# A change to a kernel

A Trainium2 kernel in raw Bass. Each change is traced through the code before it is run; then its result is given, and at the end why.

## The inputs

From the reference program:

~~~python
D_MODEL = 1024
BATCH = 1
SEQ = 1024
DEPTH = 1
N_BRANCHES = 4
BRANCH_WIDTH = D_MODEL // 4
RMS_EPS = 1e-6
CONV_WIDTH = 4
GLA_HEADS = 4
GLA_DV = BRANCH_WIDTH // GLA_HEADS
GLA_DK = GLA_DV // 2
GLA_RANK = 16
GLA_GATE_NORM = 16.0
GLA_CHUNK = 64
GLA_QK_W = GLA_HEADS * GLA_DK
GLA_V_W = GLA_HEADS * GLA_DV
LRU_WIDTH = BRANCH_WIDTH
LRU_BLOCKS = 4
LRU_C = 8.0
DIFF_HEADS = 4
DIFF_DV = BRANCH_WIDTH // DIFF_HEADS
DIFF_DH = DIFF_DV // 2
DIFF_QK_W = DIFF_HEADS * 2 * DIFF_DH
DIFF_V_W = DIFF_HEADS * DIFF_DV
Q_BLOCK = 128
GDN_HEADS = 4
GDN_DK = BRANCH_WIDTH // GDN_HEADS
GDN_DV = BRANCH_WIDTH // GDN_HEADS
GDN_CHUNK = 64
GDN_QK_W = GDN_HEADS * GDN_DK
GDN_V_W = GDN_HEADS * GDN_DV
IN_SPLITS = (GLA_QK_W, GLA_QK_W, GLA_V_W, GLA_V_W, 2 * GLA_RANK,
             LRU_WIDTH, LRU_WIDTH,
             DIFF_QK_W, DIFF_QK_W, DIFF_V_W,
             2 * GDN_QK_W + GDN_V_W, GDN_V_W, 4 * GDN_HEADS)
D_IN = sum(IN_SPLITS)
MEM_LEN = 256
XATTN_HEADS = 4
TOP_K = 2
~~~

The reference program's inputs, by name, type and shape:

~~~text
x: float32 [1, 1024, 1024]
mem: float32 [1, 256, 1024]
mix_norm: float32 [1, 1024]
w_in: float32 [1, 1024, 3120]
gla_lr_up: float32 [1, 2, 16, 128]
gla_lr_bias: float32 [1, 2, 128]
gla_norm: float32 [1, 64]
lru_conv_w: float32 [1, 4, 256]
lru_conv_b: float32 [1, 256]
lru_w_a: float32 [1, 2, 4, 64, 64]
lru_b_a: float32 [1, 2, 256]
lru_w_x: float32 [1, 2, 4, 64, 64]
lru_b_x: float32 [1, 2, 256]
lru_lambda: float32 [1, 2, 256]
diff_lq1: float32 [1, 32]
diff_lk1: float32 [1, 32]
diff_lq2: float32 [1, 32]
diff_lk2: float32 [1, 32]
diff_norm: float32 [1, 64]
gdn_conv_w: float32 [1, 4, 768]
gdn_a_log: float32 [1, 2, 4]
gdn_dt_bias: float32 [1, 2, 4]
gdn_norm: float32 [1, 64]
merge_w: float32 [1, 4, 1024, 1024]
merge_b: float32 [1, 4, 1024]
branch_up: float32 [1, 4, 256, 1024]
mix_out: float32 [1, 1024, 1024]
xattn_norm: float32 [1, 1024]
mem_norm: float32 [1, 1024]
xattn_wq: float32 [1, 1024, 1024]
xattn_wkv: float32 [1, 1024, 2048]
xattn_wo: float32 [1, 1024, 1024]
moe_norm: float32 [1, 1024]
moe_w_group: float32 [1, 1024, 4]
moe_b_group: float32 [1, 4]
moe_w_expert: float32 [1, 1024, 32]
moe_b_expert: float32 [1, 32]
moe_w1: float32 [1, 32, 1024, 512]
moe_w3: float32 [1, 32, 1024, 512]
moe_w2: float32 [1, 32, 512, 1024]
final_norm: float32 [1024]
~~~

## The kernel

This version passes the check below. Parts that the changes do not touch are left out, as marked.

~~~python
import math
from contextlib import ExitStack
import concourse.bass as bass
from concourse import mybir
P = 128
T = 1024
D = 1024
KT = D // P
TT = T // P
NH = 4
WS = 256.0
GSCALE = 1 / 16
# ... lines 13 to 19 stand in the diff
NG = 4
GE = NE // NG
DE = D // 2
# ... lines 23 to 44 left out
C_LBA = 44
C_LBX = 48
# ... lines 47 to 58 left out
    def mark(self, *key):
        self.n += 1
        assert key not in self.found, (self.name, key)
        self.found[key] = self.n
        return self.sem, 1
    def at(self, *key):
        if self.known is None:
            return self.sem, 1
        return self.sem, self.known[self.name][key]
    def last(self):
        return self.sem, self.n
def plan_panels(A):
# ... lines 71 to 73 left out
    def add(name, parts, groups):
        nk = max(k0 + s.shape[1] for s, k0, c0 in parts)
# ... lines 76 to 79 left out
    def tm(name):
        return [(name, tp) for tp in range(TT // 2)]
    def proj(name, col, groups):
        add(name, [(w_in[:, :, col:col + 256], 0, 0)], groups)
    def merge(i):
        mw = kview(A["merge_w"][i])
# ... lines 86 to 92 stand in the diff
            if (i, q) == (3, 0):
                add("late3", [(up[:, :, 128 * j:128 * j + 256], j - EARLY[0], 0) for j in EARLY[::2]],
                    [("up", 3, j, half) for j in EARLY for half in range(2)])
    def early(*qs):
        for q in qs:
            add(f"early{q}", [(kview(A["merge_w"][3])[:, :, q * 256:q * 256 + 256], 0, 0)],
                [("gate", 3, 2 * q + jt, half) for jt in range(2) for half in range(2)])
# ... lines 100 to 130 left out
def plan_schedule(panels):
    order = []
    at = [0]
# ... lines 134 to 136 left out
    def dense(*names, between=()):
        parts = []
        for n in names:
            i = index[n]
            assert i == at[0], (n, panels[at[0]]["name"])
            at[0] += 1
            groups = panels[i]["groups"]
            total = sum(parts_of(k) for k in groups)
            chunks = panels[i + 1]["nk"] // 2 if i + 1 < len(panels) else 0
            made = p = 0
            for g, kind in enumerate(groups):
                for part in range(parts_of(kind)):
                    steps = []
                    while made < chunks and made * total * 3 <= p * chunks * 4:
                        steps.append(("conv", i + 1, made))
                        made += 1
                    steps.append(("mm", i, g, part))
                    p += 1
                    if part == parts_of(kind) - 1:
                        steps.append(("evac", i, g))
                    steps.extend(("merged_pair", tile, h) for tile, h in PAIRS_AT.get(kind[1:] + (part,) if kind[0] == "gate" else None, []))
                    parts.append(steps)
            parts[-1].extend(("conv", i + 1, j) for j in range(made, chunks))
        for step in between:
            if step is not None:
                order.append(step)
            elif parts:
                order.extend(parts.pop(0))
        for steps in parts:
            order.extend(steps)
    merge = lambda i: [f"merge{i}{q}" for q in range(4)] if i != 3 else ["merge30", "late3"] + [f"merge3{q}" for q in LATE[1:]]
# ... lines 168 to 187 left out
    diff = []
    for u in range(NH * TT):
        more = u + 1 < NH * TT
        diff += [("diff_qk", u + 1)] * more + [("diff_tr", u, 0), ("diff_tr", u, 1)] + [("diff_exp", u + 1)] * more + [None]
        if u % TT == 1 and 2 <= u // TT + 1 < NH:
            diff += [("diff_stack", u // TT + 1)]
        diff += [None] + [("diff_comb", u + 1)] * more + [("diff_pv", u)] + [None] * (u % 2)
    dense(*merge(0), between=diff)
    gdn = [("fin", "diff")] + [None] * 8 + [("gdn_scal",)] + [None] * 2 + [("fin_tr", "diff")] + [None] * 2 + [("gdn_gam",)] + [None] * 2 + [("gdn_rows",)] + [None] * 2
# ... lines 197 to 209 stand in the diff
    gdn += [("gdn_back", 0)] + [None] * 6 + [("gdn_load_inv", 0), ("gdn_load_inv", 1), ("gdn_read", 1)] + [None] * 7
# ... lines 211 to 226 stand in the diff
    late += [None] * (64 - late.count(None)) + [("norm_stats", "x1", TT), None, ("norm_rows", "x1"), None]
    for tt in range(TT):
        late += [("norm_tile", "x1", tt)] + [None] * 3
    late += [None] * (64 + 32 + 18 - late.count(None))
    last = 2 * NH - 1
# ... lines 232 to 234 left out
    dense(*[f"mix{q}" for q in range(4)], *[f"wk{q}" for q in range(4)], *[f"wv{q}" for q in range(4)],
# ... lines 236 to 244 left out
def build(nc, A, out, known):
# ... lines 246 to 255 left out
    kind_of = [k for p in panels for k in p["groups"]]
    with ExitStack() as ctx:
        def sem(name):
            return ctx.enter_context(nc.semaphore(name))
        def counter(name):
            if name not in counters:
                counters[name] = Counter(sem(name), name, known)
            return counters[name]
        SB = ctx.enter_context(nc.sbuf_tensor("arena", [P, 52992], F32))
        PS = ctx.enter_context(nc.psum_tensor("psum", [P, 8, 512], F32))
        def f32(off, *shape):
            n = 1
            for s in shape:
                n *= s
            v = SB[:, off:off + n]
            if len(shape) == 2:
                v = v.rearrange("p (a b) -> p a b", b=shape[1])
            if len(shape) == 3:
                v = v.rearrange("p (a b c) -> p a b c", b=shape[1], c=shape[2])
            return v
# ... lines 276 to 285 left out
        at = [0]
# ... lines 287 to 289 left out
        ident, inc_f, inc_b, st_f, st_b, ones, bd64 = (f32(take(P), P) for _ in range(7))
# ... lines 291 to 295 left out
        H = (f16(take(4096), KT, T), f16(take(4096), KT, T))
# ... lines 297 to 303 left out
        SG_OFF = take(2048)
        SG = [f32(SG_OFF + 512 * s, 512) for s in range(4)]
        gain_row = f32(SG_OFF, D)
        BR = take(0)
        BR_N = 52992 - BR
        X = f32(BR + 8192, TT, D)
        MP = (f16(BR, KT, T), f16(BR + 4096, KT, T))
# ... lines 311 to 324 left out
        half_b = scol(32)
# ... lines 326 to 328 left out
        MEM = f32(YP_OFF, 2, D)
# ... lines 330 to 333 left out
        XO = XQ
        XP = [f32(YP_OFF + 1024 * s, 4, 256) for s in range(2)]
        XPT = [(f16(YP_OFF + 2048 + 1024 * s, 2, 512), f16(YP_OFF + 2560 + 1024 * s, 2, 512)) for s in range(2)]
        o = BR
        LXP = SB[:, o:o + 2056].rearrange("p (a b) -> p a b", b=1028)
        LU = f32(o + 2056, 2, T)
        LG_ = f32(o + 4104, 2, T)
# ... lines 341 to 343 left out
        GQK = f32(BR, 2, T)
# ... lines 345 to 355 left out
        GLRT = f32(BR + 16384, T)
# ... lines 357 to 359 left out
        DQT = (f16(BR, 2, T), f16(BR + 1024, 2, T))
        DKT = (f16(BR + 2048, 2, T), f16(BR + 3072, 2, T))
# ... lines 362 to 364 left out
        DS = [f32(BR + 12032 + 2048 * s, 2, T) for s in range(2)]
# ... lines 366 to 382 left out
        UN = BR + 11776
        LQ_OFF = (UN, YP_OFF + 2048)
        LQ = [f32(o, 2048) for o in LQ_OFF]
        NLT = [[f32(o + 1024 * d, NH, P) for d in range(2)] for o in LQ_OFF]
# ... lines 387 to 393 stand in the diff
        NU = [f32(o, 32, 32) for o in INV_OFF]
        NUT = [f32(o + 1024, 32, 32) for o in INV_OFF]
        RAW = [SB[:, o:o + 2056].rearrange("p (a b) -> p a b", b=1028) for o in (UN, BR + 8184)]
# ... lines 397 to 403 stand in the diff
        n_beta = scol(64)
        n_la = scol(64)
# ... lines 406 to 412 left out
        GAS = n_gas.rearrange("p (d c h) -> p d c h", d=2, c=TT)
# ... lines 414 to 482 left out
        def bc(ap, *shape):
            return ap.broadcast_to(list(shape))
        def heads(ap):
            return bc(ap.unsqueeze(2), P, NH, 64)
        def over(ap, n=NH):
            return bc(ap.unsqueeze(1), P, n, P)
        def products(kind, panel):
# ... lines 490 to 516 left out
            src = H2 if name == "wq" else H
# ... lines 518 to 534 left out
        late = [n for n, k in enumerate(kind_of) if k[:2] == ("up", 3) and k[2] in EARLY]
        def bank_of(n):
            return PS[:, 2 + late.index(n) % 6 if n in late else n % 2, :]
        def bank_user(n):
            if n in late:
                return late[late.index(n) - 6] if late.index(n) >= 6 else -1
# ... lines 541 to 547 stand in the diff
        def added(n):
            return counter("pool_merge" if kind_of[n][1] == 0 else "vec_merge").at(n)
        def gate_of(n):
            return g_of[("gate",) + kind_of[n][1:]]
        def up_of(n):
            return g_of[("up",) + kind_of[n][1:]]
        early = [n for n in gates if kind_of[n][1] == 3 and kind_of[n][2] in EARLY]
        def early_gate(kind):
            return f32(BR + 4096 * kind[3] + 512 * kind[2], 512)
# ... lines 557 to 565 left out
        lq_out = [sem(f"gdn_lq_out{s}") for s in range(2)]
        lq_in = [sem(f"gdn_lq_in{s}") for s in range(2)]
        rows_out = sem("gdn_rows_out")
        gam_in = [sem(f"gdn_gam_in{s}") for s in range(2)]
        eg_in = sem("gdn_eg_in")
        diag_out = [sem(f"gdn_diag_out{b}") for b in range(2)]
        diag_in = [sem(f"gdn_diag_in{b}") for b in range(2)]
        inv_out = [sem(f"gdn_inv_out{b}") for b in range(2)]
# ... lines 574 to 590 left out
        def after(eng, semaphore, value):
            if not (isinstance(value, int) and value <= 0):
                eng.wait_ge(semaphore, value)
# ... lines 594 to 630 left out
        def _(pe):
            for step in schedule:
# ... lines 633 to 816 left out
                elif what == "gdn_tm":
# ... lines 818 to 820 left out
                    if s != "nq":
                        pe.wait_ge(*(v.at("norm", "nk") if s == "nk" else a.at("silu", "nv")))
                        for j in range(4):
                            pe.wait_ge(*(a.at("ln", "nk", j) if s == "nk" else a.at("tm", "nk", j)))
                            for cc in range(2):
                                for t in range(2):
                                    c = 2 * j + cc
                                    tr = nc.tensor.transpose(PS[:, 2 + j, cc * 256 + t * P:cc * 256 + t * P + P],
# ... lines 829 to 840 left out
                    nc.tensor.transpose(PS[0:64, 6, 256:384], n_gas, ident).then_inc(*counter("pe_gdn").mark("rows"))
                elif what == "gdn_a":
                    i, part = step[1:]
                    s = i % 2
                    q, v, a, po = (counter(f"{e}_gdn") for e in ("pe", "vec", "act", "pool"))
                    for d in range(2):
                        c = i if d == 0 else TT - 1 - i
                        cs = slice(c * P, c * P + P)
                        B0, B1, B2 = (PS[:, 2 + 3 * d + b, :].rearrange("p (h n) -> p h n", h=NH) for b in range(3))
                        if part == 1:
                            if i == 0 and d == 0:
                                pe.wait_ge(*counter("act_gdnp").at("tm", "nv", 3))
# ... lines 853 to 860 stand in the diff
                                    mm = nc.tensor.matmul(bank[:, t, :], NK[hp, t % 2, cs], (NK if t < 2 else NQ)[hp, t % 2, cs],
# ... lines 862 to 872 stand in the diff
                    q, v, a, po = (counter(f"{e}_gdn") for e in ("pe", "vec", "act", "pool"))
                    for d in range(2):
                        c = i if d == 0 else TT - 1 - i
                        B0, B1, B2 = (PS[:, 2 + 3 * d + b, :].rearrange("p (h n) -> p h n", h=NH) for b in range(3))
                        if part == 0:
                            if i:
                                pe.wait_ge(*v.at("vn", i - 1, d))
# ... lines 880 to 886 stand in the diff
                            else:
                                pe.wait_ge(*v.at("z", i, d, 5))
                            for h in range(NH):
                                for rows_y, cols_y in OFF32[d] if part == 0 else (OFF[d],):
                                    mm = nc.tensor.matmul(B0[rows_y, h, cols_y], NLT[s][d][cols_y, h, rows_y], NX[d][cols_y, h, cols_y],
# ... lines 892 to 1089 left out
        def _(sp):
            for step in schedule:
# ... lines 1092 to 1110 left out
                elif step[0] == "diff_stack":
                    h = step[1]
                    if h == 0:
                        sp.wait_ge(*counter("vec_evac").at(g_of["dk", 1, 1]))
                        sp.wait_ge(*counter("vec_fin").at("y", 0))
# ... lines 1116 to 1118 left out
                    for m in range(2):
                        rows_of = slice(64 * (h % 2) + 32 * m, 64 * (h % 2) + 32 * m + 32)
                        for j in range(4):
                            to = slice(32 * j, 32 * j + 32)
# ... lines 1123 to 1129 stand in the diff
                        sp.dma_start(early_gate(kind_of[n]), A["early_gates"][m]).then_inc(gate_in, 16)
                elif step[0] == "x_again":
                    tt = step[1]
                    if tt == 0:
                        sp.wait_ge(*counter("pe_fin").at("tr", "gdn", 1))
                        sp.wait_ge(*counter("vec_fin").at("y", 3))
                    sp.dma_start(X[:, tt, :], A["x"][tt * P:tt * P + P, :]).then_inc(x_again, 16)
                elif step[0] == "mem_again":
# ... lines 1138 to 1186 left out
        def _(act):
            S = nc.scalar
            for step in schedule:
                what = step[0]
                if what == "conv":
# ... lines 1192 to 1197 left out
                    S.activation(W[i % 2][0][:, 2 * j:2 * j + 2, 0:wide], LAND[c % NLAND][:, :, 0:wide],
                                 ACT.Copy, scale=WS).then_inc(*act_hi.mark(c))
                elif what == "evac":
                    i, g = step[1:]
                    n = gid[i, g]
                    kind = kind_of[n]
                    name = kind[0]
                    bank = bank_of(n)
# ... lines 1206 to 1212 stand in the diff
                        elif gate_no[n] >= 2:
                            act.wait_ge(*counter("vec_evac").at(up_of(gates[gate_no[n] - 2])))
                        if n == g_of["gate", 1, 0, 0]:
                            act.wait_ge(par_in, 16 * N_PAR)
                            S.activation(half_b, cols[:, C_MERGEB:C_MERGEB + 32], ACT.Copy, scale=0.5).then_inc(*counter("act_bias").mark("half"))
                            act.wait_ge(*counter("act_bias").at("half"))
                        S.activation(SG[gate_no[n] % 2], bank, ACT.Tanh, scale=0.5 / WS,
                                     bias=half_b[:, 8 * kind[1] + kind[2]:8 * kind[1] + kind[2] + 1]).then_inc(*e.mark(n))
                        if n in early:
                            act.wait_ge(*e.at(n))
                            S.dma_start(A["early_gates"][early.index(n)], SG[slot]).then_inc(gate_out[slot], 16)
                    elif name in ("wk", "wv", "wq"):
# ... lines 1225 to 1228 left out
                        if name == "wq":
                            dst = XQ[0][:, kind[1], kind[2] * 512:kind[2] * 512 + 512]
                            src = bank
                        else:
                            src = bank.rearrange("p (a b) -> p a b", a=2)
# ... lines 1234 to 1247 left out
                    elif name != "up":
# ... lines 1249 to 1251 left out
                        elif name == "nba":
                            dst, src = NBA_, bank[:, 0:P]
                        elif name == "glr":
                            dst, src = GLRT[0:32, kind[2] * 512:kind[2] * 512 + 512], bank[0:32, :]
                        elif name in ("lx", "nq", "nk", "nv"):
                            base = LXP if name == "lx" else RAW_OF[name]
                            dst, src = base[:, kind[1], 2 + kind[2] * 512:2 + kind[2] * 512 + 512], bank
                        else:
                            base = {"lg": LG_, "gqk": GQK, "dq": DQT[0], "dk": DKT[0]}[name]
                            dst, src = base[:, kind[1], kind[2] * 512:kind[2] * 512 + 512], bank
                        if name == "lx" and g == 2:
                            act.wait_ge(*counter("pe_norm").at("x", "tr", TT - 1))
                        if g == 0:
# ... lines 1265 to 1270 left out
                            elif name == "nq":
                                act.wait_ge(*counter("pe_diff").at("tr", NH * TT - 1, 1))
                            elif name == "nk":
                                act.wait_ge(*counter("pe_fin").at("tr", "diff", 1))
                                act.wait_ge(*counter("vec_fin").at("y", 2))
# ... lines 1276 to 1283 stand in the diff
                    a = counter("act_norm")
                    act.wait_ge(*counter("pe_norm").at("x2", "tr", tt))
                    if tt >= 2:
                        act.wait_ge(*counter("pe_route").at("logits", tt - 2))
                    for b in range(2):
                        S.activation(XT2[tt % 2][0][:, 4 * b:4 * b + 4, :], PS[:, 2 + 2 * (tt % 2) + b, :].rearrange("p (k n) -> p k n", k=4),
                                     ACT.Copy).then_inc(*a.mark("x2", "hi", tt, b))
# ... lines 1291 to 1522 left out
                elif what == "gdn_scal":
# ... lines 1524 to 1530 left out
                    S.activation(n_al, rows[:, R_ALOG:R_ALOG + 8], ACT.Exp).then_inc(*a.mark("al"))
                elif what == "gdn_gam":
                    a, v = counter("act_gdnp"), counter("vec_gdnp")
                    act.wait_ge(*counter("pe_gdn").at("gam"))
                    S.activation(n_eg, PS[:, 6, 0:192], ACT.Exp).then_inc(*a.mark("eg"))
                elif what == "gdn_rows":
                    a = counter("act_gdnp")
                    act.wait_ge(*counter("pe_gdn").at("rows"))
                    S.activation(GROWS[:, 0, :], PS[0:64, 6, 256:384], ACT.Copy).then_inc(*a.mark("rows"))
# ... lines 1540 to 1576 stand in the diff
                    for d in range(2):
                        c = i if d == 0 else TT - 1 - i
                        if part == 0:
# ... lines 1580 to 1583 left out
                            for u in range(2):
                                r0 = 32 * d + 4 * c + 2 * u
# ... lines 1586 to 1603 left out
                elif what == "gdn_out":
                    i = step[1]
                    act.wait_ge(*counter("vec_gdn").at("qt", i, 1))
                    S.dma_start(A["gdn_lq"][i], LQ[i % 2]).then_inc(lq_out[i % 2], 16)
                elif what == "gdn_ship":
                    b = step[1]
                    act.wait_ge(*counter("act_gdn").at("diag", 4 * b + 3, 1, 3))
                    S.dma_start(A["gdn_diag"][b].rearrange("u (p c) -> p u c", c=32), GDIAG[b]).then_inc(diag_out[b], 16)
                elif what == "gdn_read":
                    b = step[1]
                    act.wait_ge(diag_out[b], 16)
# ... lines 1615 to 1621 stand in the diff
                    for n, m in enumerate((NU[b], NUT[b])):
                        S.dma_start(A["gdn_inv"][b, n].rearrange("u (b f) -> (u b) f", b=4), m.rearrange("p r c -> p (r c)")).then_inc(inv_out[b], 16)
                elif what == "gdn_load":
                    i = step[1]
                    s = i % 2
# ... lines 1627 to 1633 stand in the diff
                    S.dma_start(LQ[s], A["gdn_lq"][i]).then_inc(lq_in[s], 16)
                elif what == "gdn_load_inv":
                    i = step[1]
                    s = i % 2
                    act.wait_ge(inv_out[i // 4], 32)
# ... lines 1639 to 1646 stand in the diff
                    cs = slice(0, T) if h == 2 else slice(512 * h, 512 * h + 512)
                    if (k, h) == (KT - 1, 1):
                        S.preload_act_table_set(LN_EXP)
                    act.wait_ge(*counter("vec_merge").at(g_of["up", 3, k, min(h, 1)]))
                    S.activation(MP[0][:, k, cs], merged[:, k, cs], ACT.Copy, scale=0.5 / WS).then_inc(*a.mark("merged", k, h))
                    if (k, h) == (KT - 1, 1):
                        act.wait_ge(*counter("vec_evac").at(g_of["up", 3, KT - 1, 1]))
                        S.dma_start(gain_row, A["gains"][1].partition_broadcast(P)).then_inc(gain_in, 16)
# ... lines 1655 to 1760 left out
        def _(dve):
# ... lines 1762 to 1781 left out
            for step in schedule:
# ... lines 1783 to 1785 left out
                elif what == "conv":
# ... lines 1787 to 1790 left out
                    V.scalar_tensor_tensor(W[i % 2][1][:, 2 * j:2 * j + 2, 0:wide], LAND[c % NLAND][:, :, 0:wide], WS,
                                           W[i % 2][0][:, 2 * j:2 * j + 2, 0:wide], ALU.mult, ALU.subtract)\
                        .then_inc(*vec_lo.mark(c))
                elif what == "evac":
                    i, g = step[1:]
                    n = gid[i, g]
                    kind = kind_of[n]
                    name = kind[0]
                    bank = bank_of(n)
                    e = counter("vec_evac")
# ... lines 1801 to 1809 stand in the diff
                        dve.wait_ge(*pe_mm.at(n))
                        if not first:
                            dst = SG[2 + add_no[n] % 2]
                            if add_no[n] >= 2:
                                dve.wait_ge(*added(adds[add_no[n] - 2]))
                        V.scalar_tensor_tensor(dst, gate, 1.0, bank, ALU.add, ALU.mult).then_inc(*e.mark(n))
# ... lines 1816 to 1828 left out
                    elif name in ("wk", "wv", "wq", "dq", "dk", "dv"):
                        dve.wait_ge(*counter("act_evac").at(n))
                        if name in ("dq", "dk"):
                            hi, lo = ((DQT if name == "dq" else DKT)[s][:, kind[1], kind[2] * 512:kind[2] * 512 + 512] for s in range(2))
                            src = bank
# ... lines 1834 to 1944 left out
                    V.tensor_tensor(l_s, l_s, l_q, ALU.add).then_inc(*v.mark("sp"))
# ... lines 1946 to 1982 left out
                    V.tensor_tensor(Y[0][1], LHS, Y[0][0], ALU.subtract).then_inc(*counter("vec_fin").mark("y", 1))
# ... lines 1984 to 1996 left out
                    V.scalar_tensor_tensor(TA, TA, 0.0, TB, ALU.max, ALU.add).then_inc(*v.mark("sp", d))
# ... lines 1998 to 2019 left out
                    V.scalar_tensor_tensor(QT_, GQK[:, 0, :], 32 ** -0.5, TB, ALU.mult, ALU.mult).then_inc(*v.mark("qt", d))
# ... lines 2021 to 2066 left out
                        V.scalar_tensor_tensor(o3, o3, f["scale"], bc(gain.unsqueeze(1), P, 32, 64), ALU.mult, ALU.mult)\
# ... lines 2068 to 2162 left out
                        V.tensor_tensor(dst, dst, NSQ, ALU.mult).then_inc(*v.mark("norm", s))
# ... lines 2164 to 2178 left out
                    V.scalar_tensor_tensor(n_t[0], n_t[0], 0.0, n_la, ALU.max, ALU.add).then_inc(*v.mark("sp"))
# ... lines 2180 to 2197 left out
                elif what == "gdn_a":
                    i, part = step[1:]
                    s = i % 2
                    v, a, q, po = (counter(f"{e}_gdn") for e in ("vec", "act", "pe", "pool"))
                    for d in range(2):
                        c = i if d == 0 else TT - 1 - i
                        B1, B2 = (PS[:, 3 + 3 * d + b, :].rearrange("p (h n) -> p h n", h=NH) for b in range(2))
# ... lines 2205 to 2211 stand in the diff
                            BB = PS[:, 3 + 3 * d:5 + 3 * d, :]
                            for u in range(2):
                                dve.wait_ge(*q.at("qk", i, d, u))
                            for n, (of, to) in enumerate((("lt", NLT), ("qt", NQT))):
                                both = to[s][d].rearrange("p (u t) n -> p u (t n)", u=2)
                                V.tensor_tensor(both, BB[:, :, 256 * n:256 * n + 256], both, ALU.mult).then_inc(*v.mark(of, i, d))
                elif what == "gdn_inv":
                    b, first_row, next_row = step[1:]
# ... lines 2220 to 2226 stand in the diff
                        V.tensor_tensor(part, bc(U[:, j + 1:32, j:j + 1], P, n, j), bc(U[:, j:j + 1, 0:j], P, n, j), ALU.mult)\
                            .then_inc(*v.mark("term", b, j))
                        dve.wait_ge(*v.last())
                        V.tensor_tensor(U[:, j + 1:32, 0:j], U[:, j + 1:32, 0:j], part, ALU.subtract).then_inc(*v.mark("row", b, j))
                        dve.wait_ge(*v.last())
                    if next_row == 31:
                        V.tensor_scalar(UT, U.rearrange("p r c -> p c r"), -1.0, None, ALU.mult).then_inc(*v.mark("turned", b))
# ... lines 2234 to 2238 left out
                elif what == "gdn_c":
                    i, part = step[1:]
                    v, a, q, po = (counter(f"{e}_gdn") for e in ("vec", "act", "pe", "pool"))
                    for d in range(2):
                        c = i if d == 0 else TT - 1 - i
                        B0, B1, B2 = (PS[:, 2 + 3 * d + b, :].rearrange("p (h n) -> p h n", h=NH) for b in range(3))
# ... lines 2245 to 2428 left out
                then(V.tensor_copy(IDX[:, NE:NBLK], PS[:, 7, 300:300 + NOV]), "gates")
# ... lines 2430 to 2500 left out
        def _(pool):
# ... lines 2502 to 2534 left out
            for step in schedule:
# ... lines 2536 to 2568 left out
                elif what == "diff_pre":
                    po = counter("pool_diff")
# ... lines 2571 to 2573 left out
                elif what == "mm" and kind_of[gid[step[1], step[2]]] == ("nk", 0, 0) and step[3] == 0:
                    po = counter("pool_gdnp")
# ... lines 2576 to 2578 left out
                elif what == "mm" and kind_of[gid[step[1], step[2]]] == ("nq", 0, 0) and step[3] == 0:
                    po = counter("pool_gdnp")
                    pool.wait_ge(*counter("pe_diff").at("tr", NH * TT - 1, 1))
                    pool.wait_ge(*counter("vec_diff").at("max", NH * TT - 1, 1))
                    G.memset(RAW[0][:, :, 0:2], 0.0).then_inc(*po.mark("pad0"))
                    G.memset(RAW[0][:, :, 2 + T:4 + T], 0.0).then_inc(*po.mark("pad"))
                    for d in range(2):
                        G.memset(NS[d], 0.0).then_inc(*po.mark(*(("s0",) if d else ("s00",))))
                    pool.wait_ge(*po.last())
                elif what == "gdn_a":
# ... lines 2589 to 2599 stand in the diff
                    po, v, q = (counter(f"{e}_gdn") for e in ("pool", "vec", "pe"))
                    def spread(dst, of, d):
                        src = XZC[s][:, 8 * of + 4 * d:8 * of + 4 * d + 4, :]
                        return G.tensor_tensor(dst.rearrange("p h (b c) -> p h b c", b=4), bc(src.unsqueeze(2), P, NH, 4, 32),
                                               bc(blk_of.unsqueeze(1).unsqueeze(3), P, NH, 4, 32), ALU.mult)
                    if part == 0:
# ... lines 2606 to 2612 stand in the diff
                        for d in range(2):
                            c_ = i if d == 0 else TT - 1 - i
                            if i:
                                pool.wait_ge(*v.at("state", i - 1, d))
                            else:
                                pool.wait_ge(diag_out[1], 16)
                            k4 = NKT[:, c_, :].rearrange("p (h n) -> p h n", h=NH)
                            G.tensor_tensor(NKE[d].rearrange("p t (u n) -> p (t u) n", u=2), k4, heads(EG[:, 0, d, c_, :]), ALU.mult)\
# ... lines 2621 to 2623 left out
                elif what == "experts_first":
                    po = counter("pool_route")
# ... lines 2626 to 2663 left out
                    G.tensor_tensor(YG[0][:, tt, :], YG[0][:, tt, :], X[:, tt, :], ALU.add).then_inc(*po.mark("low", tt))
# ... lines 2665 to 2686 left out
        for gate, name in enumerate(("lru_w_a", "lru_w_x")):
# ... lines 2688 to 2696 left out
def kernel(**inputs):
# ... lines 2698 to 2707 left out
    def program(known):
        nc = _bacc.Bacc("TRN2", target_bir_lowering=False, num_devices=1)
        A = {n[3:-5]: nc.dram_tensor(n, v.shape, mybir.dt.from_np(v.dtype), kind="ExternalInput").ap()
             for n, v in arrays.items()}
        out = nc.dram_tensor("out_0_dram", (1, T, D), F32, kind="ExternalOutput").ap()
        A["gdn_lq"] = nc.dram_tensor("gdn_lq", (TT, P, 2048), F32, kind="Internal").ap()
        A["early_gates"] = nc.dram_tensor("early_gates", (2 * len(EARLY), P, 512), F32, kind="Internal").ap()
        A["gdn_rows"] = nc.dram_tensor("gdn_rows", (2, 64, P), F32, kind="Internal").ap()
        A["gdn_diag"] = nc.dram_tensor("gdn_diag", (2, 32, 4096), F32, kind="Internal").ap()
        A["gdn_inv"] = nc.dram_tensor("gdn_inv", (2, 2, 32, 4096), F32, kind="Internal").ap()
        A["xhat"] = nc.dram_tensor("xhat", (T, D), F32, kind="Internal").ap()
        A["yrows"] = nc.dram_tensor("yrows", (NBLK * P, D), F32, kind="Internal").ap()
# ... lines 2720 to 2723 left out
~~~

## The check

Each version is built for the chip and then run in the instruction-level simulator with its race detector on. The run must end, and the outputs must be finite and agree with the reference within bounds. A version can fail by a data race, a semaphore race, a deadlock, NaN or inf, wrong values, a read of memory that it has not written, or a refusal by the build. The simulator fills memory that was never written with NaN and refuses most reads of bytes that still belong to an earlier tile.

## Change 1, to the kernel above

~~~diff
--- before.py
+++ after.py
@@ -13,7 +13,7 @@
 NLAND = 4
 EARLY = (2, 3, 4, 5)
 LATE = (0, 3)
-PAIRS_AT = {(3, 1, 0, 2): [(0, 2)], (3, 6, 0, 1): [(1, 2)], (3, 6, 0, 3): [(2, 2)], (3, 6, 1, 1): [(3, 2)], (3, 6, 1, 3): [(4, 2)],
+PAIRS_AT = {(3, 6, 0, 0): [(0, 2)], (3, 6, 0, 1): [(1, 2)], (3, 6, 0, 3): [(2, 2)], (3, 6, 1, 1): [(3, 2)], (3, 6, 1, 3): [(4, 2)],
             (3, 7, 0, 1): [(5, 2)], (3, 7, 0, 3): [(6, 2)], (3, 7, 1, 2): [(7, 0)]}
 PSCALE = 16.0
 NE = 32
@@ -86,7 +86,9 @@
         up = kview(A["branch_up"][i])
         for q in range(4) if i != 3 else LATE:
             pairs = [[(kind, i, 2 * q + jt, half) for half in range(2)] for jt in range(2) for kind in ("gate", "up")]
-            if (i, q) != (3, 0):
+            if (i, q) == (3, 0):
+                pairs = pairs[::2] + pairs[1::2]
+            else:
                 pairs = [[pairs[2 * jt][half], pairs[2 * jt + 1][half]] for jt in range(2) for half in range(2)]
             add(f"merge{i}{q}", [(mw[:, :, q * 256:q * 256 + 256], 0, 0), (up[:, :, q * 256:q * 256 + 256], KT, 0)],
                 [kind for pair in pairs for kind in pair])
@@ -197,13 +199,13 @@
     gdn += [("gdn_conv", "nq")] + [None] * 8 + [("gdn_silu", "nq")] + [None] * 3 + [("gdn_ss", "nq")] + [None] * 5
     gdn += [("gdn_conv", "nk"), ("gdn_norm", "nq")] + [None] * 8 + [("gdn_silu", "nk")] + [None] * 3 + [("gdn_ss", "nk")] + [None] * 5
     gdn += [("gdn_norm", "nk"), ("gdn_conv", "nv"), None, ("gdn_tm", "nk")] + [None] * 7
-    gdn += [("gdn_silu", "nv")] + [None] * 2 + [("gdn_tm", "nv"), None]
+    gdn += [("gdn_silu", "nv"), ("gdn_first",)] + [None] * 2 + [("gdn_tm", "nv"), None]
     inv = lambda b, p: [("gdn_inv", b, 3 * p + 1, 3 * p + 4)]
-    gdn += [("gdn_a", 0, 0), None, None]
+    gdn += [("gdn_a", 0, 0), None, None, None, None]
     for i in range(TT):
         mid = {6: inv(0, 2)}.get(i, [])
         gdn += [("gdn_a", i, 1)] + {6: inv(0, 1), 7: inv(0, 4)}.get(i, []) + [None] + [("gdn_a", i + 1, 0), None] * (i + 1 < TT) + mid
-        gdn += [("gdn_a", i, 2), ("gdn_out", i)] + [("gdn_ship", 0)] * (i == 3) + [None] * (1 + (i > 0))
+        gdn += [("gdn_a", i, 2), ("gdn_out", i)] + [("gdn_ship", 0)] * (i == 3) + [None] * (1 + (i == 7))
         gdn += {4: [("gdn_read", 0), None], 5: inv(0, 0) + [None], 6: inv(0, 3) + [None], 7: [("gdn_ship", 1)]}.get(i, [])
     for p in range(5, 10):
         gdn += inv(0, p) + [None] * (2 + (p < 8)) + [("gdn_load", p - 5)] * (p < 7)
@@ -211,16 +213,15 @@
     for i in range(TT):
         for part in range(7):
             gdn += [("gdn_back", 1)] * ((i, part) == (3, 1))
-            gdn += [("gdn_c", i, part)] + [None] * (1 <= part < 6)
+            gdn += [("gdn_c", i, part)] + [None] * (1 + (i < 3 and part in (1, 4)))
             if i < 3 and part in (1, 2, 4) or (i, part) == (0, 5):
                 gdn += inv(1, 3 * i + (i > 0) + (1, 2, 4, 5).index(part))
             if part == 2 and i and i + 1 < TT:
                 gdn += [("gdn_load", i + 1), ("gdn_load_inv", i + 1)]
-    dense("nq", "nk", "nv", *merge(2), *[f"early{q}" for q in (1, 2)], between=gdn)
-    dense("nz", between=[("fin", "gdn")])
-    order += [("fin_gate", "gdn"), ("early_in",)]
+    dense("nq", "nk", "nv", *merge(2), *[f"early{q}" for q in (1, 2)], "nz", between=gdn)
     again = [x for tt in range(TT) for x in (None, ("x_again", tt))]
-    dense(*merge(3), between=[None] * 4 + [("fin_tr", "gdn"), ("mem_again",)] + [None] * 16 + [("mem_stats",)] + again)
+    dense(*merge(3), between=[("fin", "gdn"), ("fin_gate", "gdn")] + [None] * 11 + [("early_in",), ("fin_tr", "gdn"), ("mem_again",)]
+          + [None] * 12 + [("mem_stats",)] + again)
     order.append(("merged_pair", KT - 1, 1))
     late = [None] * 3 + [("norm_stats", "mem", 2)] + [None] * 2 + [("norm_rows", "mem")] + [None] * 3 + [("norm_tile", "mem", 0)]
     late += [None] * 4 + [("norm_tile", "mem", 1)]
@@ -387,7 +388,7 @@
         NQT = [[f32(o + 1024 * d + 512, NH, P) for d in range(2)] for o in LQ_OFF]
         NX, NY, NZ_ = ([f32(UN + 2048 + 1536 * d + 512 * j, NH, P) for d in range(2)] for j in range(3))
         NKE, NKD, NWK, NQD, NVN = ([f32(UN + 5120 + 1280 * d + 256 * j, 2, P) for d in range(2)] for j in range(5))
-        NGR = (NX, NZ_)
+        NGR = [[f32(BR + 8192 + 1024 * j + 512 * d, NH, P) for d in range(2)] if j < 2 else (NX, NZ_)[j % 2] for j in range(TT)]
         GDIAG = [f32(UN + 5120 + 1024 * b, 32, 32) for b in range(2)]
         XZC = [f32(BR + 10752 + 512 * s, 16, 32) for s in range(2)]
         INV_OFF = (BR + 8192, BR + 2048)
@@ -397,7 +398,7 @@
         RAW_OF = {"nq": RAW[0], "nk": RAW[1], "nv": RAW[0]}
         NVF = f32(UN + 2056, 2, T)
         NSQ = f32(UN + 4104, 2, T)
-        NZT = f32(UN, TT, 256)
+        NZT = f32(BR + 2048, TT, 256)
         NTMP = f32(UN + 2048, TT, 256)
         assert UN + 7680 <= 52992, UN
         NBA_ = scol(128)
@@ -541,7 +542,8 @@
             return max([m for m in range(n) if m not in late and (n - m) % 2 == 0], default=-1)
         block = ctx.enter_context(nc.Block())
         g_of = {k: n for n, k in enumerate(kind_of)}
-        gates = [n for n, k in enumerate(kind_of) if k[0] == "gate"]
+        kept = [n for n, k in enumerate(kind_of) if k[0] == "gate" and k[1] == 3 and k[2] < EARLY[0]]
+        gates = [n for n, k in enumerate(kind_of) if k[0] == "gate" and n not in kept]
         adds = [n for n, k in enumerate(kind_of) if k[0] == "up" and k[1] != 1]
         gate_no = {n: m for m, n in enumerate(gates)}
         add_no = {n: m for m, n in enumerate(adds)}
@@ -853,8 +855,6 @@
                                 pe.wait_ge(*counter("act_gdnp").at("egrows"))
                             if i:
                                 pe.wait_ge(*v.at("qt", i - 1, d))
-                                if d == 0:
-                                    pe.wait_ge(*a.at("diag", i - 1, 0, 3))
                             for t in range(4):
                                 for u, bank in enumerate((B1, B2)):
                                     hp = slice(64 * u, 64 * u + 64)
@@ -862,11 +862,6 @@
                                                           start=True, stop=True)
                                     if t == 3:
                                         mm.then_inc(*q.mark("qk", i, d, u))
-                        elif part == 2 and d == 0:
-                            pe.wait_ge(*v.at("qt", i, 0))
-                            for h in range(NH):
-                                tr = nc.tensor.transpose(B1[:, h, :], NLT[s][0][:, h, :], ident)
-                            tr.then_inc(*q.mark("l0", i))
                 elif what == "gdn_c":
                     i, part = step[1:]
                     s = i % 2
@@ -880,7 +875,6 @@
                                 pe.wait_ge(*(a if i - 1 < 4 else v).at("o", i - 1, d))
                             else:
                                 pe.wait_ge(*v.at("qt", TT - 1, d))
-                                pe.wait_ge(*a.at("diag", TT - 1, 0, 3))
                         if part in (0, 2):
                             if part == 0:
                                 pe.wait_ge(*po.at("z", i, d))
@@ -1123,7 +1117,7 @@
                             sp.dma_start(KSTACK[h % 2][to, m, :], DKT[j % 2][rows_of, h // 2, :]).then_inc(stack_in[h], 16)
                             sp.dma_start(QSTACK[h % 2][to, m, :], DQT[j // 2][rows_of, h // 2, :]).then_inc(stack_in[h], 16)
                 elif step[0] == "early_in":
-                    sp.wait_ge(*counter("vec_fin").at("g", "gdn"))
+                    sp.wait_ge(*counter("vec_fin").at("done", "gdn"))
                     for s in range(2):
                         sp.wait_ge(gate_out[s], 16 * len(early) // 2)
                     for m, n in enumerate(early):
@@ -1206,7 +1200,12 @@
                     e = counter("act_evac")
                     if name not in ("mix", "wo"):
                         act.wait_ge(*pe_mm.at(n))
-                    if name == "gate":
+                    if n in kept:
+                        if n == kept[0]:
+                            act.wait_ge(*counter("vec_gdn").at("state", TT - 1, 1))
+                        S.activation(early_gate(kind), bank, ACT.Tanh, scale=0.5 / WS,
+                                     bias=half_b[:, 8 * kind[1] + kind[2]:8 * kind[1] + kind[2] + 1]).then_inc(*e.mark(n))
+                    elif name == "gate":
                         slot = gate_no[n] % 2
                         if gate_no[n] >= 2 and gates[gate_no[n] - 2] in early:
                             act.wait_ge(gate_out[slot], 16 * sum(m < n and gate_no[m] % 2 == slot for m in early))
@@ -1276,8 +1275,7 @@
                             elif name == "nv":
                                 act.wait_ge(*counter("vec_gdnp").at("conv", "nq", 1))
                             elif name == "nz":
-                                act.wait_ge(*counter("pe_gdn").at("o", TT - 1, 1))
-                                act.wait_ge(*counter("vec_gdn").at("state", TT - 1, 1))
+                                act.wait_ge(inv_out[1], 32)
                         S.activation(dst, src, ACT.Copy, scale=1 / WS).then_inc(*e.mark(n))
                 elif what == "x2_tile":
                     tt = step[1]
@@ -1540,37 +1538,36 @@
                     S.activation(GROWS[:, 1, :], PS[0:64, 6, 256:384], ACT.Exp).then_inc(*a.mark("egrows"))
                     act.wait_ge(*a.at("egrows"))
                     S.dma_start(A["gdn_rows"].rearrange("k r n -> r k n"), GROWS).then_inc(rows_out, 16)
+                elif what == "gdn_first":
+                    act.wait_ge(*counter("vec_gdnp").at("conv", "nk", 1))
+                    act.wait_ge(rows_out, 16)
+                    for j in range(2):
+                        for d in range(2):
+                            r0 = 32 * d + 4 * (j if d == 0 else TT - 1 - j)
+                            S.dma_start(NGR[j][d], A["gdn_rows"][0, r0:r0 + 4].partition_broadcast(P)).then_inc(gam_in[j], 16)
                 elif what == "gdn_a":
                     i, part = step[1:]
                     a, v, q, po = (counter(f"{e}_gdn") for e in ("act", "vec", "pe", "pool"))
                     if part == 0:
-                        for j in ((0, 1) if i == 0 else (i + 1,) if i + 1 < TT else ()):
-                            if j == 0:
-                                act.wait_ge(*counter("vec_gdnp").at("norm", "nk"))
-                                act.wait_ge(*counter("act_gdnp").at("tm", "nv", 3))
-                                act.wait_ge(rows_out, 16)
-                            for d in range(2):
-                                if j >= 2:
-                                    act.wait_ge(*a.at("dt", j - 2, d))
-                                r0 = 32 * d + 4 * (j if d == 0 else TT - 1 - j)
-                                S.dma_start(NGR[j % 2][d], A["gdn_rows"][0, r0:r0 + 4].partition_broadcast(P)).then_inc(gam_in[j % 2], 16)
                         for d in range(2):
                             c = i if d == 0 else TT - 1 - i
-                            act.wait_ge(gam_in[i % 2], 32 * (i // 2) + 32)
-                            for h in range(NH):
-                                S.activation(NGR[i % 2][d][:, h, :], NGR[i % 2][d][:, h, :], ACT.Relu, scale=-1.0, bias=GAS[:, d, c, h:h + 1])\
-                                    .then_inc(*a.mark("low", i, d, h))
-                            act.wait_ge(*a.last())
+                            act.wait_ge(*po.at("diff", i, d))
                             if i:
                                 act.wait_ge(*po.at("dts", i - 1, d))
-                            S.activation(NY[d], NGR[i % 2][d], ACT.Exp, scale=-1.0).then_inc(*a.mark("dt", i, d))
+                            S.activation(NY[d], NGR[i][d], ACT.Exp).then_inc(*a.mark("dt", i, d))
+                        j = i + 2
+                        for d in range(2):
+                            if j < TT:
+                                act.wait_ge(*(a.at("dt", j - 2, d) if j >= 4 else counter("act_gdnp").at("tm", "nv", 3)))
+                                r0 = 32 * d + 4 * (j if d == 0 else TT - 1 - j)
+                                S.dma_start(NGR[j][d], A["gdn_rows"][0, r0:r0 + 4].partition_broadcast(P)).then_inc(gam_in[j % 2], 16)
                     elif part == 2:
                         for d in range(2):
-                            act.wait_ge(*(v.at("lt", i, 1) if d else q.at("l0", i)))
+                            act.wait_ge(*v.at("lt", i, d))
                             for b in range(4):
                                 bp = slice(32 * b, 32 * b + 32)
-                                src = NLT[i % 2][1][bp] if d else PS[bp, 3, :].rearrange("p (h n) -> p h n", h=NH)
-                                S.activation(GDIAG[i // 4][bp, 8 * (i % 4) + 4 * d:8 * (i % 4) + 4 * d + 4, :], src[:, :, bp], ACT.Copy)                                    .then_inc(*a.mark("diag", i, d, b))
+                                S.activation(GDIAG[i // 4][bp, 16 * d + 4 * (i % 4):16 * d + 4 * (i % 4) + 4, :], NLT[i % 2][d][bp, :, bp], ACT.Copy)\
+                                    .then_inc(*a.mark("diag", i, d, b))
                 elif what == "gdn_c":
                     i, part = step[1:]
                     a, v, q = (counter(f"{e}_gdn") for e in ("act", "vec", "pe"))
@@ -1615,7 +1612,11 @@
                     if b:
                         for u in range(2):
                             act.wait_ge(*counter("pe_gdn").at("qk", TT - 1, 1, u))
-                    S.dma_start(NU[b].rearrange("p r c -> p (r c)"), A["gdn_diag"][b].rearrange("u (b f) -> (u b) f", b=4)).then_inc(diag_in[b], 16)
+                    else:
+                        act.wait_ge(*counter("act_gdn").at("dt", 1, 1))
+                    for d, m in enumerate((NUT[b], NU[b])):
+                        S.dma_start(m[64 * d:64 * d + 64].rearrange("p r c -> p (r c)"),
+                                    A["gdn_diag"][b, 16 * d:16 * d + 16].rearrange("u (b f) -> (u b) f", b=4)).then_inc(diag_in[b], 16)
                 elif what == "gdn_back":
                     b = step[1]
                     act.wait_ge(*counter("vec_gdn").at("inv", b))
@@ -1627,7 +1628,6 @@
                     q = counter("pe_gdn")
                     act.wait_ge(lq_out[s], 16 * TT // 2)
                     if i < 2:
-                        act.wait_ge(*q.at("l0", TT - 2 + i))
                         act.wait_ge(*counter("act_gdn").at("diag", TT - 2 + i, 1, 3))
                     else:
                         act.wait_ge(*q.at("o", i - 2, 1))
@@ -1639,8 +1639,10 @@
                     if i >= 2:
                         act.wait_ge(*counter("pe_gdn").at("o", i - 2, 1))
                     for n in range(2):
-                        S.dma_start(XZC[s][:, 8 * n:8 * n + 8, :],
-                                    A["gdn_inv"][i // 4, n, 8 * (i % 4):8 * (i % 4) + 8].rearrange("u (p c) -> p u c", c=32)).then_inc(lq_in[s], 16)
+                        for d in range(2):
+                            u0 = 16 * d + 4 * (i % 4)
+                            S.dma_start(XZC[s][:, 8 * n + 4 * d:8 * n + 4 * d + 4, :],
+                                        A["gdn_inv"][i // 4, n, u0:u0 + 4].rearrange("u (p c) -> p u c", c=32)).then_inc(lq_in[s], 16)
                 elif what == "merged_pair":
                     a = counter("act_pair")
                     k, h = step[1:]
@@ -1801,9 +1803,8 @@
                     if name == "up":
                         first = kind[1] == 1
                         dst = merged[:, kind[2], kind[3] * 512:kind[3] * 512 + 512]
-                        gate = SG[gate_no[gate_of(n)] % 2]
+                        gate = early_gate(kind) if gate_of(n) in early + kept else SG[gate_no[gate_of(n)] % 2]
                         if gate_of(n) in early:
-                            gate = early_gate(kind)
                             dve.wait_ge(gate_in, 16 * len(early))
                         else:
                             dve.wait_ge(*counter("act_evac").at(gate_of(n)))
@@ -2205,7 +2206,7 @@
                         if part == 1:
                             dve.wait_ge(*po.at("dts", i, d))
                             if i >= 2:
-                                dve.wait_ge(*(a.at("diag", i - 2, 1, 3) if d else q.at("l0", i - 2)))
+                                dve.wait_ge(*a.at("diag", i - 2, d, 3))
                             V.tensor_tensor(NLT[s][d], NQT[s][d], bc(BES[:, d, c, :].unsqueeze(2), P, NH, P), ALU.mult)\
                                 .then_inc(*v.mark("dt1", i, d))
                             dve.wait_ge(*v.last())
@@ -2220,7 +2221,9 @@
                     v = counter("vec_gdn")
                     U, UT = NU[b], NUT[b]
                     if first_row == 1:
-                        dve.wait_ge(diag_in[b], 16)
+                        dve.wait_ge(diag_in[b], 32)
+                        V.tensor_copy(U[0:64], UT[0:64].rearrange("p r c -> p c r")).then_inc(*v.mark("forward", b))
+                        dve.wait_ge(*v.last())
                     for j in range(first_row, next_row):
                         n = 31 - j
                         part = n_tmp[:, 0:n * j].rearrange("p (r c) -> p r c", c=j)
@@ -2589,11 +2592,20 @@
                     i, part = step[1:]
                     s = i % 2
                     po, v, q, a = (counter(f"{e}_gdn") for e in ("pool", "vec", "pe", "act"))
-                    if part == 1:
+                    if part == 0:
+                        for d in range(2):
+                            c_ = i if d == 0 else TT - 1 - i
+                            if i == 0:
+                                pool.wait_ge(*counter("vec_gdnp").at("gam", 1))
+                            pool.wait_ge(gam_in[i % 2], 32 * (i // 2) + 32)
+                            G.tensor_tensor(NGR[i][d], NGR[i][d], bc(GAS[:, d, c_, :].unsqueeze(2), P, NH, P), ALU.subtract)\
+                                .then_inc(*po.mark("diff", i, d))
+                    elif part == 1:
                         for d in range(2):
                             pool.wait_ge(*a.at("dt", i, d))
                             after(pool, lq_out[s], 16 * (i // 2))
-                            G.tensor_tensor(NQT[s][d], NY[d], over(inc_b if d else inc_f), ALU.mult).then_inc(*po.mark("dts", i, d))
+                            G.affine_select(out=NQT[s][d], in_=NY[d], compare_op=ALU.is_ge, fill=0.0, base=0,
+                                            pattern=[[0, NH], [-1 if d else 1, P]], channel_multiplier=1 if d else -1).then_inc(*po.mark("dts", i, d))
                 elif what == "gdn_c":
                     i, part = step[1:]
                     s = i % 2
@@ -2606,7 +2618,7 @@
                         for d in range(2):
                             if i:
                                 pool.wait_ge(*q.at("v", i - 1, d))
-                            pool.wait_ge(lq_in[s], 48 * (i // 2) + 48)
+                            pool.wait_ge(lq_in[s], 80 * (i // 2) + 80)
                             spread(NX[d], d, d).then_inc(*po.mark("x", i, d))
                             spread(NZ_[d], 1 - d, d).then_inc(*po.mark("z", i, d))
                     elif part == 1:
~~~

### Trace

1. The hunks, in order.
- `PAIRS_AT`: pair (0,2) moves to gate (3,6,0), part 0.
- `merge30`: four gates, then four ups.
- Schedule: `gdn_first` added, `None` counts changed, "nz" joins the gdn `dense`; `fin`, `fin_gate` and `early_in` move inside `merge(3)`.
- `NGR[0..1]` at BR+8192..10240; j≥2 in `NX`/`NZ_`. `NZT` moves to BR+2048.
- `kept` gates leave `gates`.
- PE: `l0` transposes and two `diag` waits removed.
- SP: `early_in` waits on "done".
- ACT: kept evac into `early_gate`; nz waits on `inv_out[1]`; `gdn_first`; Relu dropped; `GDIAG` reindexed; split `gdn_read` and `gdn_load_inv`.
- DVE: gate choice, `diag` wait, `diag_in` 32, transposing copy.
- Pool: subtract, `affine_select`, `lq_in` 80.

2. Semaphore counts.
- `gam_in[0]`: `gdn_first` adds 32. `gdn_a` i=0 adds 32 more for j=2, issued after the ACT waits on `diff(0,d)`, which follow Pool's wait for 32. So 32 comes only from j=0. Pool i=2 waits for 64; j=4 is issued in step i=2 after `diff(2,d)`. Last: i=7 waits for 128, made of j=1,3,5,7.
- `lq_in`: 16 + 4×16 = 80 per trip, matching `80 * (i // 2) + 80`.
- `diag_in`: two DMAs give 32, and DVE waits for 32.
All three add up.

3. `gdn_first` writes BR+8192..10240. `RAW[1]` spans BR+8184..10240. Who still reads it? The nk conv, covered by `act.wait_ge(...at("conv", "nk", 1))`. The pad memsets precede that conv, since it reads them and the kernel above passes the check. `NU[0]` (BR+8192..9216) and `NUT[0]` (..10240) alias `NGR[0]` and `NGR[1]`; `gdn_read` b=0 waits on `dt(1,1)`, count-wise after all four Exp reads. That wait closes it.

4. `NGR[2]=NX` and `NGR[3]=NZ_` alias `NVF`/`NSQ` (UN+2056..6152). The loads wait on `tm nv 3`. The old explicit wait on `norm nk` is gone, but PE's nk transposes wait on `v.at("norm","nk")`, and nv transposes wait on `a.at("tm","nk",j)`, so `tm nv 3` implies it. For j≥4 the load waits on `dt(j-2,d)`, which itself waited on Pool's `diff`. `NY[d]` rewrite waits on `dts(i-1,d)`.

5. Can Exp overflow? The old value was exp(−relu(g−x)) = exp(min(x−g,0)) times a mask. The new value is exp(x−g), unclamped, then selected. On the kept triangle the two agree where x−g ≤ 0. Select for d=0: −p+n ≥ 0 keeps n ≥ p; d=1 keeps p ≥ n. The definitions of `inc_f`/`inc_b` are left out. On the masked triangle the argument is +|cumulative decay| over up to 128 tokens. The Trainium skill, "ScalarE: Activation LUTs", says exp overflows for far positive inputs. In fp32 that is past about 88.7, an average decay of 0.69 per token over 128 tokens. The decay is built from `n_al` = exp(A_log) and a softplus (`"sp"`); the input scales are not printed. A gated delta rule decay of exp(A_log)·softplus(·) can reach that. Inf would then sit in `NY` until `affine_select` fills 0.0, so the outputs stay finite, but inf exists on the way. Possible, data dependent.

6. `GDIAG` and inversion layout. Index u = 16d + 4(i%4) + h. DRAM row u holds (p c); read back as partition 4u+b with r=p%32. u 0..15 fills partitions 0..63, going to `NUT[b][0:64]` (d=0, untransposed); u 16..31 goes to `NU[b][64:128]`. The copy writes `U[0:64]` as the transpose, which replaces the `l0` result. One SBUF input, start partition 0, different regions: legal. `UT[64:128]` holds older bytes until "turned" writes it all. `gdn_back` restores u order, and `u0 = 16*d + 4*(i%4)` matches. The mapping is consistent.

7. Removed waits. `diag(i-1,0,3)` and `diag(TT-1,0,3)` guarded bank 3 reads that no longer exist. `NLT[s][0]` now has ACT as reader; DVE's rewrite waits on `diag(i-2,d,3)`. `gdn_load` waits on `diag(TT-2+i,1,3)`, marked after d=0. `gdn_read` b=1 keeps its `qk` waits for BR+2048. Nothing is left uncovered here.

8. `NZT` at BR+2048..4096 covers `NU[1]`,`NUT[1]`. Its evac waits on `inv_out[1]` at 32, the two `gdn_back` stores. Is `gdn_back 1` ahead on the ACT queue? Parts are 4 per group (8 k-tiles) judging by `PAIRS_AT` part indices 0..3; up groups' count is in left-out `parts_of`. `None` count before `gdn_back 1`: 16+16+16+8+3+4 = 63; loop 2×8+7 = 23... per trip 1+1+1, giving 8+7+9+3 = 27, total 90; 13; 6+7; three trips of 9 and one more: 90+13+13+28 = 144. Parts before nz: 48 for nq/nk/nv, 64 plus ups for merge 2, 32 early: at least 160 with one part per up. The first nz evac comes later than 144. No cycle here. Total `None`s are 116+27+35 = 178; the nz parts fall within or just after.

9. Other readers of BR+2048..4096 during `gdn_c`: `NKT`, `NK`, `NQ` layouts are left out. `NUT[1]` already lived there behind the `qk` wait, so `NK`-type data is dead there by then.

10. Kept gates write `early_gate`: half 0 at BR+0..1024, half 1 at BR+4096..5120. `NZT` (2048..4096) is avoided. `kept[0]` waits on `state(TT-1,1)`; the former wait on `pe_gdn o(TT-1,1)` is not repeated. If `NQ`/`NKT`/`O` occupy those bytes is in left-out lines. `fin gdn` precedes in schedule order, but only waits order it. The PE matmul of the gate follows the last `o` matmul on PE, and ACT waits on `pe_mm.at(n)`; the Trainium skill, "TensorE: Matmul & The Clock Gate", states that matmuls finish in program order. PE readers are thus covered. DVE readers in `fin` of these bytes would be a race; not shown.

11. `early_in` writes BR+1024..3072 and BR+5120..7168, overlapping `NZT`. It waits on `vec_fin ("done","gdn")` in place of "g". The marking line is left out; a missing key would raise at build. `fin_gate` precedes it in the schedule. Early ups come in `late3`, after 11 `None`s have spent 11 of the 16 gate parts, so `early_in` is queued before them.

12. `gate_no` after removing `kept`: gate (3,6,0) waits on the up of `gates[no-2]`, which is in `early`, so it takes the `gate_out` branch. Slots stay 4+4 over eight early gates. `bank_of` for four gates in a row alternates n%2, with `bank_user` n−2. Pair (0,2) now follows all `merge30` ups, so its `vec_merge` wait is satisfiable. `MP[0]` k=0,1 write BR+0..1024, after up (3,k,1); kept gate (3,1,0) at BR+512..1024 is read by up (3,1,0), earlier. MP[0] k=0 covers BR+0..512 only, after its readers.

13. Forecast. No certain fault appears in the printed lines: counts, aliases and layouts close. Ranked risks: first met, the unclamped Exp of step 5 producing inf in `NY`, which depends on data and is masked afterwards; then a race at kept gates or `early_in` on unseen layouts. The riskiest new access is the kept gate write, closed for PE by `pe_mm.at(n)` and for the state by `state(TT-1,1)`. A pass is the single likeliest outcome, with inf close behind.

Verdict before the run: it passes the check (chance of passing: 50 in 100).

### Result

The version produced NaN or inf.

~~~text
NonfiniteError: dt.float32@arena_set+42240:[[52992, 128], [1, 512]]_acted has 383 nonfinite elements, 0.58441162109375%
~~~

## Trying a fix

Step 5 found it: the 383 nonfinite elements of the message's [128, 512] activation output come from the unclamped Exp. `affine_select` masks too late. The exponent must be capped at zero before Exp; Relu on ScalarE does that.

~~~diff
--- before.py
+++ after.py
@@ -1555,5 +1555,7 @@
                             if i:
                                 act.wait_ge(*po.at("dts", i - 1, d))
-                            S.activation(NY[d], NGR[i][d], ACT.Exp).then_inc(*a.mark("dt", i, d))
+                            S.activation(NGR[i][d], NGR[i][d], ACT.Relu, scale=-1.0).then_inc(*a.mark("low", i, d))
+                            act.wait_ge(*a.last())
+                            S.activation(NY[d], NGR[i][d], ACT.Exp, scale=-1.0).then_inc(*a.mark("dt", i, d))
                         j = i + 2
                         for d in range(2):
~~~

Relu with scale -1 leaves max(g-x, 0), so Exp with scale -1 stays within 0 and 1, and the kept triangle is unchanged. The in-place write follows `diff`, Exp waits for `low`, and every reload or alias still waits for `dt`. The remaining risk is a fault hidden until now: `early_in` over `NZT`, or the kept gates, on layouts left out. A pass is more likely than not. Chance of passing: 73 in 100.

The patched version passed the check.

The patch changes no other activation, so its pass ties the reported result to this Exp. The run confirms that bounding the exponent removes the nonfinite result and that no second fault stood behind it in this check; the patched version was not run on a chip. This is a cure: the inf is never formed. It gives up dropping the Relu: one `ACT.Relu` per direction returns where four stood, while the subtraction and `affine_select` stay on Pool. No hunk was tested alone.

## Why change 1 failed

The deciding rule comes from the message: a nonfinite activation result stops the run, even if a later instruction discards it. Before the change, `ACT.Relu` ahead of `ACT.Exp, scale=-1.0` gave exp(min(x−g, 0)), which never exceeds 1.

By the code the select would replace infs in masked positions with 0.0, so likely only the checker objects; not run on a chip.

The trace in hindsight. Step 5 found the fault: "Inf would then sit in `NY` until `affine_select` fills 0.0". It closed with "Possible, data dependent". Step 13 then discounted it as "masked afterwards" and called a pass "the single likeliest outcome".

The error was in the weighing: a later mask was taken to lessen the risk. The check lists NaN or inf as a failure, and this run shows that an inf "on the way" counts. Where x−g ≤ 0 the removed clamp had no effect, by step 5's own algebra, so its likely work was to bound the masked triangle. That was a printed sign that the exponents there were unsafe to leave unbounded. The input scales are left out, so certainty was not available, but NaN or inf should have ranked first.

Step 8's fragment "2×8+7 = 23" is stray; its totals 63, 90, 144 and 178 recount correctly. The suspected races at the kept gates and `early_in` did not show: the patch leaves those lines alone, and the patched version passed. Step 12 says that gate (3,6,0) "waits on the up of `gates[no-2]`", which is false as worded, but its sentence ends rightly at the `gate_out` branch: the code waits on `gate_out[slot]` and skips the `elif` that waits on the up.

To carry over. When a change drops a clamp before an Exp and masks after it, show that the exponent cannot overflow over the masked entries too, or bound it there. This check rejects an inf in the activation's result even when a later select discards it.
